# A change to a kernel

A Trainium2 kernel in Tile for eight cores. Each change is traced through the code before it is run; then its result is given, and at the end why.

## The inputs

From the reference program:

~~~python
D_MODEL = 1024
BATCH = 1
SEQ = 512
DEPTH = 1
DEC_BATCH = 1
DEC_SEQ = 256
PAST_LEN = 128
D_MIX = D_MODEL
ATTN_WIDTH = D_MIX // 2
POOL_WIDTH = D_MIX - ATTN_WIDTH
V_HEAD_DIM = 128
MLA_HEADS = ATTN_WIDTH // V_HEAD_DIM
QK_NOPE_DIM = 128
QK_ROPE_DIM = 64
QK_DIM = QK_NOPE_DIM + QK_ROPE_DIM
Q_LORA_RANK = 384
KV_LORA_RANK = 256
ROPE_THETA = 10000.0
Q_BLOCK = 128
POOL_WINDOWS = (2, 4, 8, 16)
N_POOL_GROUPS = len(POOL_WINDOWS)
POOL_CH = POOL_WIDTH // N_POOL_GROUPS
IN_WIDTH = Q_LORA_RANK + KV_LORA_RANK + QK_ROPE_DIM + POOL_WIDTH
N_GROUPS = 4
EXPERTS_PER_GROUP = 8
N_EXPERTS = N_GROUPS * EXPERTS_PER_GROUP
TOP_K = 2
EXPERT_HIDDEN = 256
EPS = 1e-6
kernel_name = "hymba_mla_pool_hmoe_encoder"
_drawn_inputs = setup_float32
def setup_float32(seed: int = 0) -> dict:
    key = jax.random.key(0)
    ks = jax.random.split(key, 22)
    f32 = jnp.float32
    def nrm(k, shape, fan_in):
        return jax.random.normal(k, shape, f32) * (fan_in ** -0.5)
    def gain(k, shape):
        return 1.0 + 0.1 * jax.random.normal(k, shape, f32)
    return {
        "x_prompt": jax.random.normal(ks[0], (BATCH, SEQ, D_MODEL), f32),
        "x_sample": jax.random.normal(ks[1], (DEC_BATCH, DEC_SEQ, D_MODEL), f32),
        "g_attn_norm": gain(ks[2], (DEPTH, D_MODEL)),
        "w_in": nrm(ks[3], (DEPTH, D_MODEL, IN_WIDTH), D_MODEL),
        "g_q_lat": gain(ks[4], (DEPTH, Q_LORA_RANK)),
        "g_kv_lat": gain(ks[5], (DEPTH, KV_LORA_RANK)),
        "w_uq": nrm(ks[6], (DEPTH, Q_LORA_RANK, MLA_HEADS * QK_DIM), Q_LORA_RANK),
        "w_ukv": nrm(ks[7], (DEPTH, KV_LORA_RANK, MLA_HEADS * (QK_NOPE_DIM + V_HEAD_DIM)), KV_LORA_RANK),
        "g_q_head": gain(ks[8], (DEPTH, QK_DIM)),
        "g_k_head": gain(ks[9], (DEPTH, QK_DIM)),
        "w_pool": nrm(ks[10], (DEPTH, N_POOL_GROUPS, POOL_CH, POOL_CH), POOL_CH),
        "pool_scale": gain(ks[11], (DEPTH, POOL_WIDTH)),
        "w_out": nrm(ks[12], (DEPTH, D_MIX, D_MODEL), D_MIX),
        "g_ffn_norm": gain(ks[13], (DEPTH, D_MODEL)),
        "w_group_router": nrm(ks[14], (DEPTH, D_MODEL, N_GROUPS), D_MODEL),
        "b_group_router": 0.01 * jax.random.normal(ks[15], (DEPTH, N_GROUPS), f32),
        "w_expert_router": nrm(ks[16], (DEPTH, D_MODEL, N_EXPERTS), D_MODEL),
        "b_expert_router": 0.01 * jax.random.normal(ks[17], (DEPTH, N_EXPERTS), f32),
        "w_gate": nrm(ks[18], (DEPTH, N_EXPERTS, D_MODEL, EXPERT_HIDDEN), D_MODEL),
        "w_up": nrm(ks[19], (DEPTH, N_EXPERTS, D_MODEL, EXPERT_HIDDEN), D_MODEL),
        "w_down": nrm(ks[20], (DEPTH, N_EXPERTS, EXPERT_HIDDEN, D_MODEL), EXPERT_HIDDEN),
    }
def setup_float32(seed=0):
    import zlib
    import numpy as np
    out = dict(_drawn_inputs(seed))
    spreads = {}
    factors = {'g_q_lat': 3.152,
     'g_q_head': 3.731,
     'g_k_head': 3.481,
     'b_group_router': 46.914,
     'b_expert_router': 4.928}
    for name, (base, spread) in spreads.items():
        noise = np.random.default_rng([zlib.crc32(name.encode()), seed]).standard_normal(out[name].shape)
        drawn = base * np.exp(spread * noise) if base else spread * noise
        out[name] = __import__('jax').numpy.asarray(drawn.astype(out[name].dtype))
    for name, factor in factors.items():
        out[name] = (out[name] * factor).astype(out[name].dtype)
    return out
def setup_inputs():
    return {k: jnp.asarray(v).astype(jnp.bfloat16) for k, v in setup_float32(0).items()}
~~~

## The kernel

This version passes the check below.

~~~python
import numpy as np
import ml_dtypes
import concourse.bass as bass
from concourse import mybir
BF = mybir.dt.bfloat16
HF = mybir.dt.float16
F32 = mybir.dt.float32
U32 = mybir.dt.uint32
ACT = mybir.ActivationFunctionType
ALU = mybir.AluOpType
AX = mybir.AxisListType
G8 = [list(range(8))]
EPS = 1e-6
CAP = 16
BIG = 1.0e30
def input_shard_spec():
    ax = ("core_a", "core_b", "hbm")
    return {
        "w_gate": (None, ax, None, None),
        "w_up": (None, ax, None, None),
        "w_down": (None, ax, None, None),
    }
def _tables():
    wins = (2, 4, 8, 16)
    band = np.zeros((8, 128, 4, 96), np.float32)
    rope = np.zeros((8, 96, 2, 64), np.float32)
    inv = 1.0 / (10000.0 ** (np.arange(0, 64, 2, dtype=np.float32) / 64))
    for c in range(8):
        pos = np.zeros(128, np.int64)
        seq = np.zeros(128, np.int64)
        pos[0:64] = c * 64 + np.arange(64)
        pos[64:96] = c * 32 + np.arange(32)
        seq[64:96] = 1
        pos[96:104] = c * 64 - 8 + np.arange(8)
        pos[104:112] = c * 64 + 64 + np.arange(8)
        pos[112:120] = c * 32 - 8 + np.arange(8)
        pos[120:128] = c * 32 + 32 + np.arange(8)
        seq[112:128] = 1
        for t in range(96):
            S = 512 if seq[t] == 0 else 256
            for g, w in enumerate(wins):
                lo = max(pos[t] - w // 2, 0)
                hi = min(pos[t] + (w - w // 2 - 1) + 1, S)
                sel = (seq == seq[t]) & (pos >= lo) & (pos < hi)
                band[c, sel, g, t] += 1.0 / (hi - lo)
                band[c, t, g, t] -= 1.0
        ang = pos[:96, None].astype(np.float32) * inv[None, :]
        rope[c, :, 0, :] = np.cos(np.concatenate([ang, ang], 1))
        rope[c, :, 1, :] = np.concatenate([-np.sin(ang), np.sin(ang)], 1)
    const = np.zeros((128, 272), np.float32)
    const[:, 0:128] = np.eye(128)
    t = np.arange(96)
    const[0:96, 128:224] = (t[:, None] < t[None, :]) - 100.0 * np.eye(96)
    const[:, 224:256] = np.arange(32)[None, :]
    const[:, 256:272] = np.arange(16)[None, :] - 100.0
    return band, rope, const
def kernel(tc, ins, outs):
    nc = tc.nc
    band, rope, const = _tables()
    bf = ml_dtypes.bfloat16
    percore = np.zeros((8, 128, 320), np.float32)
    percore[:, :, 0:192] = np.ascontiguousarray(band.reshape(8, 128, 384).astype(bf)).view(np.float32)
    percore[:, 0:96, 192:320] = rope.reshape(8, 96, 128)
    percore_d = nc.inline_tensor(percore.reshape(8 * 128, 320), name="percore_c")
    const_d = nc.inline_tensor(const.astype(np.float16), name="const_c")
    with tc.sbuf_pool(name="sb", bufs=1) as sb, \
         tc.tile_pool(name="ps", bufs=7, space=bass.MemoryType.PSUM) as ps, \
         tc.tile_pool(name="psw", bufs=1, space=bass.MemoryType.PSUM) as psw, \
         tc.manual_schedule():
        def S(shape, dt, name, tag=None):
            return sb.tile(shape, dt, name=name, tag=tag or name)
        def P(name, dt=F32):
            return ps.tile([128, 512 if dt == F32 else 1024], dt, name=name, tag="b")
        V, A, G, T = nc.vector, nc.scalar, nc.gpsimd, nc.tensor
        hot = S([128, 512], HF, "hot")
        V.memset(hot[:], 0.0)
        hotp = psw.tile([128, 512], F32, name="hotp")
        def warm(n):
            for _ in range(n):
                T.matmul(hotp[:], hot[:, 0:128], hot[:], start=True, stop=True)
        warm(8)
        pid = nc.sync.partition_id()
        win = ins["w_in"][0].rearrange("(k p) c -> p k c", p=128)
        w_kv = S([128, 8, 320], BF, "w_kv")
        w_q = S([128, 8, 384], BF, "w_q")
        w_u = S([128, 8, 512], BF, "w_u", "t8")
        ukv = S([128, 2, 1024], BF, "ukv")
        uq = S([128, 3, 768], BF, "uq")
        cst = S([128, 272], HF, "cst")
        idh, trit, iot = cst[:, 0:128], cst[0:96, 128:224], cst[:, 224:272]
        xb = S([128, 1024], BF, "xb")
        vec = S([32, 128], BF, "vec")
        ga = S([8, 128], BF, "ga")
        gb = S([8, 128], BF, "gb")
        pcb = S([128, 320], F32, "pcb")
        bandt = pcb[:, 0:192].bitcast(BF).rearrange("p (a b) -> p a b", a=4)
        ropec = pcb[0:96, 192:320].rearrange("p (a b) -> p a b", a=2)
        gr = S([96, 2, 64], BF, "gr")
        wpool = S([128, 4, 128], BF, "wpool")
        br = S([96, 40], BF, "br")
        wr = S([128, 8, 40], BF, "wr")
        mhalf = S([128, 4], F32, "mhalf")
        qTr = S([128, 2, 2, 96], HF, "qTr")
        wo = S([128, 8, 1024], BF, "wo", "t16")
        dum = S([1, 1], F32, "dum")
        G.memset(mhalf[:], -0.5)
        V.memset(gb[:], 0.0)
        V.memset(vec[:], 0.0)
        G.memset(br[:, 4:8], -BIG)
        G.memset(wr[:, :, 4:8], 0.0)
        G.memset(qTr[:], 0.0)
        xp, xs = ins["x_prompt"][0], ins["x_sample"][0]
        def row(q, t, r, n, ap):
            q.dma_start(out=t[r:r + n, :], in_=ap.rearrange("(k p) -> k p", p=128))
        A.dma_start(out=cst[:], in_=const_d[:, :])
        row(A, ga, 0, 8, ins["g_attn_norm"][0])
        row(G, gb, 0, 2, ins["g_kv_lat"][0])
        row(G, gb, 2, 3, ins["g_q_lat"][0])
        row(G, gb, 5, 1, ins["g_q_head"][0][0:128])
        row(G, gb, 6, 1, ins["g_k_head"][0][0:128])
        A.activation(dum[:], mhalf[0:1, 0:1], ACT.Exp)
        Y = nc.sync
        Y.dma_start(out=xb[0:64, :], in_=xp[bass.ds(pid * 64, 64), :])
        Y.dma_start(out=xb[64:96, :], in_=xs[bass.ds(pid * 32, 32), :])
        Y.dma_start(out=w_kv[:, 0:4, :], in_=win[:, 0:4, 384:704])
        Y.dma_start(out=w_kv[:, 4:8, :], in_=win[:, 4:8, 384:704])
        Y.dma_start(out=pcb[:], in_=percore_d[bass.ds(pid * 128, 128), :])
        Y.dma_start(out=ukv[:], in_=ins["w_ukv"][0].rearrange("(k p) c -> p k c", p=128))
        Y.dma_start(out=gr[:, 1, :], in_=ins["g_k_head"][0][128:192].partition_broadcast(96))
        Y.dma_start(out=w_q[:], in_=win[:, :, 0:384])
        Y.dma_start(out=gr[:, 0, :], in_=ins["g_q_head"][0][128:192].partition_broadcast(96))
        Y.dma_start(out=uq[:], in_=ins["w_uq"][0].rearrange("(k p) c -> p k c", p=128))
        Y.dma_start(out=xb[96:104, :], in_=xp[bass.ds(((pid + 7) & 7) * 64 + 56, 8), :])
        Y.dma_start(out=xb[104:112, :], in_=xp[bass.ds(((pid + 1) & 7) * 64, 8), :])
        Y.dma_start(out=xb[112:120, :], in_=xs[bass.ds(((pid + 7) & 7) * 32 + 24, 8), :])
        Y.dma_start(out=xb[120:128, :], in_=xs[bass.ds(((pid + 1) & 7) * 32, 8), :])
        for kk in range(2):
            row(Y, vec, 4 * kk, 4 + 4 * kk, ins["pool_scale"][0] if kk == 0 else ins["g_ffn_norm"][0])
        Y.dma_start(out=w_u[:], in_=win[:, :, 704:1216])
        def rsq(out, in_, n):
            r0 = 96 if in_.shape[0] == 32 else 0
            G.tensor_tensor(out=out, in0=in_, in1=mhalf[r0:r0 + in_.shape[0], 0:n], op=ALU.pow)
        kTg = S([128, 8, 576], HF, "kTg", "t9")
        vP = S([128, 4, 512], HF, "vP")
        vS = S([128, 2, 512], HF, "vS")
        catT = [S([128, 4, 96], HF, f"catT{j}") for j in range(2)]
        with tc.collective(replica_groups=G8, shared_outs=[vP[:], vS[:], kTg[:]], sems=2) as cc:
            idb = S([128, 128], BF, "idb")
            V.tensor_copy(idb[:], idh)
            gps = P("gps", BF)
            T.transpose(gps[:, 0:8], ga[:], idb[0:8, 0:8])
            gaT = S([128, 16], F32, "gaT")
            V.tensor_copy(gaT[:, 0:8], gps[:, 0:8])
            xT = S([128, 8, 128], HF, "xT")
            xps = P("xps", BF)
            for k in range(8):
                T.transpose(xps[:, k * 96:(k + 1) * 96], xb[0:96, k * 128:(k + 1) * 128], idb[0:96, 0:96])
            for k in range(2):
                V.tensor_tensor(
                    out=xT[:, 4 * k:4 * k + 4, 0:96], in0=xps[:, k * 384:k * 384 + 384].rearrange("p (k t) -> p k t", k=4),
                    in1=gaT[:, 4 * k:4 * k + 4].unsqueeze(2).to_broadcast([128, 4, 96]), op=ALU.mult)
            junk = S([128, 1024], BF, "junk", "jk")
            ssx = S([128, 1], F32, "ssx")
            vx = S([128, 1], F32, "vx")
            rx = S([128, 1], F32, "rx")
            evx = S([96, 1], F32, "evx")
            def xstat(r0, r1):
                A.activation(junk[r0:r1, :], xb[r0:r1, :], ACT.Square, accum_out=ssx[r0:r1, :])
                V.tensor_scalar(out=vx[r0:r1, :], in0=ssx[r0:r1, :], scalar1=1.0 / 1024, scalar2=EPS,
                                op0=ALU.mult, op1=ALU.add)
                rsq(rx[r0:r1, :], vx[r0:r1, :], 1)
            xstat(0, 96)
            V.tensor_scalar(out=evx[:], in0=vx[0:96, :], scalar1=EPS, scalar2=None, op0=ALU.mult)
            rA = S([96, 2, 64], F32, "rA")
            rB = S([96, 2, 64], F32, "rB")
            def ropetab(i):
                V.tensor_tensor(out=rA[:, i, :], in0=ropec[:, 0, :], in1=gr[:, i, :], op=ALU.mult)
                V.tensor_tensor(out=rB[:, i, 0:32], in0=ropec[:, 1, 0:32], in1=gr[:, i, 32:64], op=ALU.mult)
                V.tensor_tensor(out=rB[:, i, 32:64], in0=ropec[:, 1, 32:64], in1=gr[:, i, 0:32], op=ALU.mult)
            def latent_T(ps_, width, ncol, gcol, nm, pre):
                cn = S([96, width], HF, nm + "cn")
                (A.copy if nm == "cq" else V.tensor_copy)(cn[:], ps_[0:96, 0:width])
                jk = S([96, width], BF, nm + "jk")
                ss = S([96, 1], F32, nm + "ss")
                A.activation(jk[:], cn[:], ACT.Square, accum_out=ss[:])
                tp = P(nm + "tp", HF)
                for k in range(ncol):
                    T.transpose(tp[:, k * 96:(k + 1) * 96], cn[:, k * 128:(k + 1) * 128], idh[0:96, 0:96])
                warm(pre)
                cT = S([128, ncol, 96], HF, nm + "cT")
                V.tensor_tensor(
                    out=cT[:], in0=tp[:, 0:ncol * 96].rearrange("p (k t) -> p k t", k=ncol),
                    in1=gaT[:, gcol:gcol + ncol].unsqueeze(2).to_broadcast([128, ncol, 96]), op=ALU.mult)
                v = S([96, 1], F32, nm + "v")
                V.scalar_tensor_tensor(out=v[:], in0=ss[:], scalar=1.0 / width, in1=evx[:],
                                       op0=ALU.mult, op1=ALU.add)
                return cT, v
            warm(2)
            pkv = P("pkv")
            for k in range(8):
                T.matmul(pkv[0:96, 0:320], xT[:, k, 0:96], w_kv[:, k, :], start=(k == 0), stop=(k == 7))
            gbs = P("gbs", BF)
            T.transpose(gbs[:, 0:8], gb[:], idb[0:8, 0:8])
            V.tensor_copy(gaT[:, 8:16], gbs[:, 0:8])
            warm(3)
            ckT, vkv = latent_T(pkv, 256, 2, 8, "ckv", 3)
            rkv = S([96, 1], F32, "rkv")
            rsq(rkv[:], vkv[:], 1)
            kv = [P(f"kv{n}") for n in range(2)]
            for n in range(2):
                for k in range(2):
                    T.matmul(kv[n][0:96, :], ckT[:, k, :], ukv[:, k, n * 512:(n + 1) * 512],
                             start=(k == 0), stop=(k == 1))
            kr = S([96, 64], F32, "kr")
            V.tensor_scalar(out=kr[:], in0=pkv[0:96, 256:320], scalar1=rx[0:96, :], scalar2=None, op0=ALU.mult)
            jkr = S([96, 64], BF, "jkr")
            sskr = S([96, 1], F32, "sskr")
            A.activation(jkr[:], kr[:], ACT.Square, accum_out=sskr[:])
            ropetab(1)
            krr = S([96, 64], F32, "krr")
            krt = S([96, 64], F32, "krt")
            V.tensor_tensor(out=krt[:, 0:32], in0=kr[:, 32:64], in1=rB[:, 1, 0:32], op=ALU.mult)
            V.tensor_tensor(out=krt[:, 32:64], in0=kr[:, 0:32], in1=rB[:, 1, 32:64], op=ALU.mult)
            V.tensor_tensor(out=krr[:], in0=kr[:], in1=rA[:, 1, :], op=ALU.mult)
            V.tensor_tensor(out=krr[:], in0=krr[:], in1=krt[:], op=ALU.add)
            ivk = S([96, 1], F32, "ivk")
            V.tensor_scalar(out=ivk[:], in0=vkv[:], scalar1=192.0, scalar2=None, op0=ALU.mult)
            V.reciprocal(ivk[:], ivk[:])
            kre = S([96, 1], F32, "kre")
            V.tensor_scalar(out=kre[:], in0=sskr[:], scalar1=1.0 / 192, scalar2=EPS, op0=ALU.mult, op1=ALU.add)
            vown = S([96, 4, 128], HF, "vown")
            ksq = S([96, 4, 128], BF, "ksq")
            kss = S([96, 4], F32, "kss")
            kvr = S([96, 4], F32, "kvr")
            rk = S([96, 4], F32, "rk")
            rkn = S([96, 4], F32, "rkn")
            kvv = [kv[n][0:96].rearrange("p (h c) -> p h c", h=2) for n in range(2)]
            for n in range(2):
                hs = slice(2 * n, 2 * n + 2)
                A.activation(ksq[:, hs], kvv[n][:, :, 0:128], ACT.Square)
                V.tensor_reduce(out=kss[:, hs], in_=ksq[:, hs], axis=AX.X, op=ALU.add)
            V.tensor_scalar(out=kvr[:], in0=kss[:], scalar1=ivk[:], scalar2=kre[:], op0=ALU.mult, op1=ALU.add)
            rsq(rk[:], kvr[:], 4)
            for n in range(2):
                A.activation(vown[:, 2 * n:2 * n + 2], kvv[n][:, :, 128:256], ACT.Copy, scale=rkv[:])
            warm(2)
            pq = P("pq")
            for k in range(8):
                T.matmul(pq[0:96, 0:384], xT[:, k, 0:96], w_q[:, k, :], start=(k == 0), stop=(k == 7))
            V.tensor_scalar(out=rkn[:], in0=rk[:], scalar1=rkv[:], scalar2=None, op0=ALU.mult)
            kn = S([96, 768], HF, "kn")
            for h in (0, 2, 1, 3):
                if h < 2:
                    V.tensor_scalar(out=kn[:, h * 128:(h + 1) * 128], in0=kvv[0][:, h, 0:128],
                                    scalar1=rkn[:, h:h + 1], scalar2=None, op0=ALU.mult)
                else:
                    A.activation(kn[:, h * 128:(h + 1) * 128], kvv[1][:, h - 2, 0:128], ACT.Copy,
                                 scale=rkn[:, h:h + 1])
            V.tensor_tensor(out=kn[:, 512:768].rearrange("p (h c) -> p h c", h=4),
                            in0=krr[:].unsqueeze(1).to_broadcast([96, 4, 64]),
                            in1=rk[:].unsqueeze(2).to_broadcast([96, 4, 64]), op=ALU.mult)
            warm(3)
            ktp = P("ktp", HF)
            for j in range(6):
                T.transpose(ktp[:, j * 96:(j + 1) * 96], kn[:, j * 128:(j + 1) * 128], idh[0:96, 0:96])
            kTo = S([128, 576], HF, "kTo")
            V.tensor_copy(kTo[:], ktp[:, 0:576])
            vo2 = vown[:].rearrange("p h c -> p (h c)")
            i3 = cc.remote_dma_broadcast_einops(kTg[:], kTo[:], remote_sem=cc.sems[1], repeat="R p f -> S p R f")
            i1 = cc.remote_dma_broadcast_einops(vP[:], vo2[0:64, :], remote_sem=cc.sems[0],
                                                repeat="R (b a) f -> S (R a) b f", sizes={"b": 4})
            i2 = cc.remote_dma_broadcast_einops(vS[:], vo2[64:96, :], remote_sem=cc.sems[0],
                                                repeat="R (b a) f -> S (R a) b f", sizes={"b": 2})
            G.memset(wpool[0:1, :, 0:1], 0.0)
            Y.dma_start(out=wpool[:], in_=ins["w_pool"][0].rearrange("g c d -> c g d"))
            wov = ins["w_out"][0].rearrange("(k p) c -> p k c", p=128)
            for kk in (4, 6, 0, 2):
                Y.dma_start(out=wo[:, kk:kk + 2, :], in_=wov[:, kk:kk + 2, :])
            Y.dma_start(out=br[:, 0:4], in_=ins["b_group_router"][0].partition_broadcast(96))
            Y.dma_start(out=br[:, 8:40], in_=ins["b_expert_router"][0].partition_broadcast(96))
            Y.dma_start(out=wr[:, :, 0:4], in_=ins["w_group_router"][0].rearrange("(k p) c -> p k c", p=128))
            Y.dma_start(out=wr[:, :, 8:40], in_=ins["w_expert_router"][0].rearrange("(k p) c -> p k c", p=128))
            wg = [S([128, 8, 256], BF, f"wg{e}") for e in range(4)]
            wu = [S([128, 8, 256], BF, f"wu{e}") for e in range(4)]
            wd = [S([128, 2, 1024], BF, f"wd{e}") for e in range(4)]
            for e in range(4):
                Y.dma_start(out=wg[e][:], in_=ins["w_gate"][0, e].rearrange("(k p) c -> p k c", p=128))
                if e < 3:
                    Y.dma_start(out=wu[e][:], in_=ins["w_up"][0, e].rearrange("(k p) c -> p k c", p=128))
            cqT, vq = latent_T(pq, 384, 3, 10, "cq", 2)
            qp = [P(f"qp{n}") for n in range(2)]
            for n in range(2):
                for k in range(3):
                    T.matmul(qp[n][0:96, 0:384], cqT[:, k, :], uq[:, k, n * 384:(n + 1) * 384],
                             start=(k == 0), stop=(k == 2))
            ropetab(0)
            gqk = S([128, 1], F32, "gqk")
            V.tensor_tensor(out=gqk[:], in0=gaT[:, 13:14], in1=gaT[:, 14:15], op=ALU.mult)
            evq = S([96, 1], F32, "evq")
            V.tensor_scalar(out=evq[:], in0=vq[:], scalar1=192 * EPS, scalar2=None, op0=ALU.mult)
            xstat(96, 128)
            hps = P("hps", BF)
            for k in range(8):
                T.transpose(hps[:, k * 32:(k + 1) * 32], xb[96:128, k * 128:(k + 1) * 128], idb[96:128, 96:128])
            vps = P("vps", BF)
            T.transpose(vps[:, 0:32], vec[:], idb[0:32, 0:32])
            V.tensor_tensor(
                out=xT[:, :, 96:128], in0=hps[:, 0:256].rearrange("p (k t) -> p k t", k=8),
                in1=gaT[:, 0:8].unsqueeze(2).to_broadcast([128, 8, 32]), op=ALU.mult)
            vT = S([128, 32], F32, "vT")
            V.tensor_copy(vT[:], vps[:, 0:32])
            qsq = S([96, 4, 192], BF, "qsq")
            qss = S([96, 4], F32, "qss")
            qr = S([96, 4, 64], F32, "qr")
            qt = S([96, 4, 64], F32, "qt")
            qpv = [qp[n][0:96, 0:384].rearrange("p (h c) -> p h c", h=2) for n in range(2)]
            A.activation(qsq[:, 0:2, :], qpv[0], ACT.Square)
            V.tensor_reduce(out=qss[:, 0:2], in_=qsq[:, 0:2], axis=AX.X, op=ALU.add)
            for h in (2, 3):
                A.activation(qsq[:, h, :], qpv[1][:, h - 2], ACT.Square, accum_out=qss[:, h:h + 1])
            qv = S([96, 4], F32, "qv")
            V.tensor_scalar(out=qv[:], in0=qss[:], scalar1=evq[:], scalar2=None, op0=ALU.add)
            rq = S([96, 4], F32, "rq")
            rsq(rq[:], qv[:], 4)
            warm(1)
            pu = P("pu")
            for k in range(8):
                T.matmul(pu[:], xT[:, k, :], w_u[:, k, :], start=(k == 0), stop=(k == 7))
            warm(1)
            for n in range(2):
                hs = slice(2 * n, 2 * n + 2)
                V.tensor_tensor(out=qt[:, hs, 0:32], in0=qpv[n][:, :, 160:192],
                                in1=rB[:, 0, 0:32].unsqueeze(1).to_broadcast([96, 2, 32]), op=ALU.mult)
                V.tensor_tensor(out=qt[:, hs, 32:64], in0=qpv[n][:, :, 128:160],
                                in1=rB[:, 0, 32:64].unsqueeze(1).to_broadcast([96, 2, 32]), op=ALU.mult)
                V.tensor_tensor(out=qr[:, hs], in0=qpv[n][:, :, 128:192],
                                in1=rA[:, 0, :].unsqueeze(1).to_broadcast([96, 2, 64]), op=ALU.mult)
            V.tensor_tensor(out=qr[:], in0=qr[:], in1=qt[:], op=ALU.add)
            qn = S([96, 768], HF, "qn")
            for h in (0, 2, 1, 3):
                if h < 2:
                    V.tensor_scalar(out=qn[:, h * 128:(h + 1) * 128], in0=qpv[0][:, h, 0:128],
                                    scalar1=rq[:, h:h + 1], scalar2=None, op0=ALU.mult)
                else:
                    A.activation(qn[:, h * 128:(h + 1) * 128], qpv[1][:, h - 2, 0:128], ACT.Copy,
                                 scale=rq[:, h:h + 1])
            V.tensor_tensor(out=qn[:, 512:768].rearrange("p (h c) -> p h c", h=4), in0=qr[:],
                            in1=rq[:].unsqueeze(2).to_broadcast([96, 4, 64]), op=ALU.mult)
            qtp = P("qtp", HF)
            for j in range(6):
                T.transpose(qtp[:, j * 96:(j + 1) * 96], qn[:, j * 128:(j + 1) * 128], idh[0:96, 0:96])
            qT = S([128, 4, 96], HF, "qT")
            V.tensor_scalar(out=qT[:], in0=qtp[:, 0:384].rearrange("p (h t) -> p h t", h=4), scalar1=gqk[:],
                            scalar2=None, op0=ALU.mult)
            qrp = qtp[:, 384:576].rearrange("p (j t) -> p j t", j=2)
            V.tensor_copy(qTr[0:64, :, 0, :], qrp[0:64])
            V.tensor_copy(qTr[64:128, :, 1, :], qrp[64:128])
            ub = S([128, 512], HF, "ub")
            A.activation(ub[:], pu[:], ACT.Copy, scale=rx[:])
            dps = P("dps")
            for g in range(4):
                T.matmul(dps[:, g * 96:(g + 1) * 96], ub[:, g * 128:(g + 1) * 128], bandt[:, g, :],
                         start=True, stop=True)
            dT = S([128, 4, 96], HF, "dT")
            A.copy(dT[:], dps[:, 0:384].rearrange("p (g t) -> p g t", g=4))
            mps = P("mps")
            for g in range(4):
                T.matmul(mps[:, g * 96:(g + 1) * 96], wpool[:, g, :], dT[:, g, :], start=True, stop=True)
            V.tensor_tensor(out=catT[1][:], in0=mps[:, 0:384].rearrange("p (g t) -> p g t", g=4),
                            in1=vT[:, 0:4].unsqueeze(2).to_broadcast([128, 4, 96]), op=ALU.mult)
            wr32 = S([128, 8, 40], F32, "wr32")
            G.tensor_tensor(out=wr32[:], in0=wr[:], in1=vT[:, 4:12].unsqueeze(2).to_broadcast([128, 8, 40]),
                            op=ALU.mult)
            idf = S([96, 96], F32, "idf")
            A.copy(idf[:], idh[0:96, 0:96])
            cc.wait_inc(cc.sems[0], i1 + i2, acquire=[vP[:], vS[:]])
            cc.wait_inc(cc.sems[1], i3, acquire=[kTg[:]])
        xr = [S([128, 8, 256], HF, f"xr{j}") for j in range(2)]
        xg = [S([128, 8, 4, 64], HF, f"xg{j}") for j in range(2)]
        with tc.collective(replica_groups=G8, shared_outs=[xr[0][:], xr[1][:]], sems=2) as cc:
            def keys(blk, t0, nb):
                return kTg[:, :, blk * 96 + t0:blk * 96 + t0 + nb * 16].rearrange("p r (b a) -> p b r a", b=nb)
            sc = [P(f"sc{hp}") for hp in range(3)]
            for hp in range(2):
                for hh in range(2):
                    h = hp * 2 + hh
                    o = sc[hp][hh * 64:hh * 64 + 64, :].rearrange("p (b r a) -> p b r a", b=4, r=8)
                    T.matmul(o, qT[:, h, 0:64], keys(h, 0, 4), start=True, stop=False)
                    T.matmul(o, qTr[:, hp, hh, 0:64], keys(4 + hp, 0, 4), start=False, stop=True)
            for h in range(4):
                o = sc[2][h * 32:h * 32 + 32, 0:256].rearrange("p (b r a) -> p b r a", b=2, r=8)
                T.matmul(o, qT[:, h, 64:96], keys(h, 64, 2), start=True, stop=False, tile_position=(0, h * 32))
                T.matmul(o, qTr[:, h // 2, h % 2, 64:96], keys(4 + h // 2, 64, 2), start=False, stop=True,
                         tile_position=(0, h * 32))
            nks = (512, 512, 256)
            pr, sm = [], []
            def norm(j):
                rc_ = S([128, 1], F32, f"rc{j}")
                V.reciprocal(rc_[:], sm[j][:])
                V.tensor_scalar(out=pr[j][:], in0=pr[j][:], scalar1=rc_[:], scalar2=None, op0=ALU.mult)
            def smax(i):
                nm_ = S([128, 1], F32, f"mx{i}")
                V.tensor_reduce(out=nm_[:], in_=sc[i][:, 0:nks[i]], axis=AX.X, op=ALU.max, negate=True)
                pr.append(S([128, nks[i]], HF, f"pr{i}"))
                sm.append(S([128, 1], F32, f"sm{i}"))
                A.activation(pr[i][:], sc[i][:, 0:nks[i]], ACT.Exp, bias=nm_[:], accum_out=sm[i][:])
            PT = []
            def ptrans(i):
                nb = nks[i] // 128
                tp = P(f"ptp{i}", HF)
                for b in range(nb):
                    T.transpose(tp[:, b * 128:(b + 1) * 128], pr[i][:, b * 128:(b + 1) * 128], idh)
                pt = S([128, nb, 128], HF, f"pt{i}")
                (A.copy if i == 1 else V.tensor_copy)(pt[:], tp[:, 0:nb * 128].rearrange("p (b q) -> p b q", b=nb))
                PT.append(pt)
            mix = [P(f"mix{n}") for n in range(2)]
            def mixk(k):
                for n in range(2):
                    T.matmul(mix[n][0:96, :], catT[1][:, k, :], wo[:, 4 + k, n * 512:(n + 1) * 512],
                             start=False, stop=False)
            for n in range(2):
                T.matmul(mix[n][0:96, :], idb[0:96, 0:96], xb[0:96, n * 512:(n + 1) * 512], start=True, stop=False)
            mixk(0)
            mixk(1)
            smax(0)
            smax(1)
            norm(0)
            smax(2)
            norm(1)
            norm(2)
            ptrans(0)
            ptrans(1)
            mixk(2)
            ptrans(2)
            aps = [P(f"aps{j}") for j in range(2)]
            for h in range(4):
                for b in range(4):
                    T.matmul(aps[h // 2][:, (h % 2) * 96:(h % 2) * 96 + 64], vP[:, b, h * 128:(h + 1) * 128],
                             PT[h // 2][:, b, (h % 2) * 64:(h % 2) * 64 + 64], start=(b == 0), stop=(b == 3))
            for h in range(4):
                for b in range(2):
                    T.matmul(aps[h // 2][:, (h % 2) * 96 + 64:(h % 2) * 96 + 96], vS[:, b, h * 128:(h + 1) * 128],
                             PT[2][:, b, h * 32:h * 32 + 32], start=(b == 0), stop=(b == 1))
            mixk(3)
            V.tensor_copy(catT[0][:, 0:2], aps[0][:, 0:192].rearrange("p (h t) -> p h t", h=2))
            A.copy(catT[0][:, 2:4], aps[1][:, 0:192].rearrange("p (h t) -> p h t", h=2))
            for n in range(2):
                for k in range(4):
                    T.matmul(mix[n][0:96, :], catT[0][:, k, :], wo[:, k, n * 512:(n + 1) * 512],
                             start=False, stop=(k == 3))
            hf = [S([96, 512], F32, f"hf{n}") for n in range(2)]
            hss = [S([96, 1], F32, f"hss{n}") for n in range(2)]
            hjk = [S([96, 512], BF, f"hjk{n}") for n in range(2)]
            htp = [P(f"htp{n}") for n in range(2)]
            hT = S([128, 2, 4, 96], F32, "hT")
            V.tensor_copy(hf[0][:], mix[0][0:96, :])
            A.copy(hf[1][:], mix[1][0:96, :])
            for n in range(2):
                for k in range(4):
                    T.transpose(htp[n][:, k * 96:(k + 1) * 96], hf[n][:, k * 128:(k + 1) * 128], idf[:])
            A.activation(hjk[0][:], hf[0][:], ACT.Square, accum_out=hss[0][:])
            V.tensor_copy(hT[:, 0], htp[0][:, 0:384].rearrange("p (k t) -> p k t", k=4))
            V.scalar_tensor_tensor(out=hjk[1][:], in0=hf[1][:], scalar=1.0, in1=hf[1][:], op0=ALU.mult, op1=ALU.mult,
                                   accum_out=hss[1][:])
            A.copy(hT[:, 1], htp[1][:, 0:384].rearrange("p (k t) -> p k t", k=4))
            hv = S([96, 1], F32, "hv")
            V.tensor_tensor(out=hv[:], in0=hss[0][:], in1=hss[1][:], op=ALU.add)
            V.tensor_scalar(out=hv[:], in0=hv[:], scalar1=1.0 / 1024, scalar2=EPS, op0=ALU.mult, op1=ALU.add)
            rh = S([96, 1], F32, "rh")
            rsq(rh[:], hv[:], 1)
            hb = S([96, 1024], HF, "hb")
            for n in range(2):
                A.activation(hb[:, n * 512:(n + 1) * 512], hf[n][:], ACT.Copy, scale=rh[:])
            lps = P("lps")
            for k in range(8):
                T.matmul(lps[0:96, 0:40], hT[:, k // 4, k % 4, :], wr32[:, k, :], start=(k == 0), stop=(k == 7))
            lg = S([96, 40], F32, "lg")
            V.scalar_tensor_tensor(out=lg[:], in0=lps[0:96, 0:40], scalar=rh[:], in1=br[:],
                                   op0=ALU.mult, op1=ALU.add)
            gm = S([96, 8], F32, "gm")
            gi = S([96, 8], U32, "gi")
            V.max(gm[:], lg[:, 0:8])
            V.max_index(gi[:], gm[:], lg[:, 0:8])
            gmask = S([96, 4], F32, "gmask")
            V.tensor_scalar(out=gmask[:], in0=iot[0:96, 0:4], scalar1=gi[:, 0:1], scalar2=-BIG,
                            op0=ALU.not_equal, op1=ALU.mult)
            le = S([96, 32], F32, "le")
            V.tensor_tensor(out=le[:].rearrange("p (g e) -> p g e", g=4),
                            in0=lg[:, 8:40].rearrange("p (g e) -> p g e", g=4),
                            in1=gmask[:].unsqueeze(2).to_broadcast([96, 4, 8]), op=ALU.add)
            em = S([96, 8], F32, "em")
            ei = S([96, 8], U32, "ei")
            V.max(em[:], le[:])
            V.max_index(ei[:], em[:], le[:])
            oh0 = S([96, 32], HF, "oh0")
            V.tensor_scalar(out=oh0[:], in0=iot[0:96, 0:32], scalar1=ei[:, 0:1], scalar2=None, op0=ALU.is_equal)
            mk = S([96, 32], HF, "mk")
            V.scalar_tensor_tensor(out=mk[:], in0=iot[0:96, 0:32], scalar=ei[:, 1:2], in1=oh0[:],
                                   op0=ALU.is_equal, op1=ALU.add)
            warm(8)
            rps = P("rps")
            T.matmul(rps[0:96, 0:32], trit, mk[:], start=True, stop=True)
            sel = S([96, 32, CAP], HF, "sel")
            V.tensor_tensor(out=sel[:], in0=iot[0:96, 32:48].unsqueeze(1).to_broadcast([96, 32, CAP]),
                            in1=rps[0:96, 0:32].unsqueeze(2).to_broadcast([96, 32, CAP]), op=ALU.is_equal)
            warm(2)
            sel2 = sel[:].rearrange("p e i -> p (e i)")
            incs = []
            for k in range(8):
                gp = P(f"gp{k}")
                T.matmul(gp[:], hb[:, k * 128:(k + 1) * 128], sel2, start=True, stop=True)
                src = gp[:].rearrange("p (s c) -> p s c", s=8)
                dst = xg[k // 4][:, :, k % 4, :]
                if k % 2 == 0:
                    V.tensor_scalar(out=dst, in0=src, scalar1=vT[:, 4 + k:5 + k], scalar2=None, op0=ALU.mult)
                else:
                    A.activation(dst, src, ACT.Copy, scale=vT[:, 4 + k:5 + k])
                if k % 4 == 3:
                    incs.append(cc.remote_dma_broadcast_einops(
                        xr[k // 4][:], xg[k // 4][:].rearrange("p s k c -> p s (k c)"),
                        remote_sem=cc.sems[k // 4], rearrange="R p S f -> S p R f"))
            op = [P(f"op{n}") for n in range(2)]
            for n in range(2):
                T.matmul(op[n][0:96, :], idf[:], hf[n][:], start=True, stop=False)
            G.memset(wd[0][0:1, :, 0:1], 0.0)
            for e in range(4):
                Y.dma_start(out=wd[e][:], in_=ins["w_down"][0, e].rearrange("(k p) c -> p k c", p=128))
                if e == 0:
                    Y.dma_start(out=wu[3][:], in_=ins["w_up"][0, 3].rearrange("(k p) c -> p k c", p=128))
            for j in range(2):
                cc.wait_inc(cc.sems[j], incs[j], acquire=[xr[j][:]])
        d21 = S([96, 1], F32, "d21")
        V.tensor_tensor(out=d21[:], in0=em[:, 1:2], in1=em[:, 0:1], op=ALU.subtract)
        t21 = S([96, 1], F32, "t21")
        A.activation(t21[:], d21[:], ACT.Exp)
        ngm = S([96, 1], F32, "ngm")
        V.tensor_scalar(out=ngm[:], in0=gm[:, 0:1], scalar1=-1.0, scalar2=None, op0=ALU.mult)
        gex = S([96, 4], F32, "gex")
        gsum = S([96, 1], F32, "gsum")
        A.activation(gex[:], lg[:, 0:4], ACT.Exp, bias=ngm[:], accum_out=gsum[:])
        A.activation(dum[:], mhalf[0:1, 0:1], ACT.Silu)
        oh1 = S([96, 32], F32, "oh1")
        V.tensor_tensor(out=oh1[:], in0=mk[:], in1=oh0[:], op=ALU.subtract)
        cw = S([96, 32], F32, "cw")
        V.scalar_tensor_tensor(out=cw[:], in0=oh1[:], scalar=t21[:], in1=oh0[:],
                               op0=ALU.mult, op1=ALU.add)
        den = S([96, 1], F32, "den")
        V.scalar_tensor_tensor(out=den[:], in0=t21[:], scalar=1.0, in1=gsum[:], op0=ALU.add, op1=ALU.mult)
        w1 = S([96, 1], F32, "w1")
        V.reciprocal(w1[:], den[:])
        V.tensor_scalar(out=cw[:], in0=cw[:], scalar1=w1[:], scalar2=None, op0=ALU.mult)
        sw = S([96, 4, 8, CAP], HF, "sw")
        V.tensor_tensor(
            out=sw[:].rearrange("p e r i -> p r e i"), in0=sel[:].rearrange("p (r e) i -> p r e i", e=4),
            in1=cw[:].rearrange("p (r e) -> p r e", e=4).unsqueeze(3).to_broadcast([96, 8, 4, CAP]), op=ALU.mult)
        ys = S([128, 4, 1024], BF, "ys")
        yr = S([128, 4, 1024], BF, "yr")
        fo = S([96, 2, 512], BF, "fo")
        fa = [S([96, 8, 512], BF, f"fa{n}", ("t9", "t8")[n]) for n in range(2)]
        xrv = [xr[j][:].rearrange("p r (k e i) -> p r k e i", k=4, e=4) for j in range(2)]
        hps_ = [P(f"hp{e}") for e in range(4)]
        def gate_up(e, j, halves=(0, 1)):
            for half in halves:
                wt = (wg, wu)[half][e]
                for m in range(2):
                    c0 = half * 256 + m * 128
                    o = hps_[e][:, c0:c0 + 128].rearrange("p (r i) -> p r i", r=8)
                    for k in range(4):
                        T.matmul(o, wt[:, j * 4 + k, m * 128:(m + 1) * 128], xrv[j][:, :, k, e, :],
                                 start=(j == 0 and k == 0 and c0 == 0), stop=(j == 1 and k == 3 and c0 == 384))
        hid = [None] * 4
        def act(e):
            sg = S([128, 256], F32, f"sg{e}")
            A.activation(sg[:], hps_[e][:, 0:256], ACT.Silu)
            hid[e] = S([128, 256], BF, f"hid{e}")
            V.tensor_tensor(out=hid[e][:], in0=sg[:], in1=hps_[e][:, 256:512], op=ALU.mult)
        def down(e, cc):
            yp = [P(f"yp{e}{n}") for n in range(2)]
            for n in range(2):
                for m in range(2):
                    T.matmul(yp[n][:], hid[e][:, m * 128:(m + 1) * 128],
                             wd[e][:, m, n * 512:(n + 1) * 512], start=(m == 0), stop=(m == 1))
            V.tensor_copy(ys[:, e, 0:512], yp[0][:])
            A.copy(ys[:, e, 512:1024], yp[1][:])
            return cc.remote_dma_broadcast_einops(yr[:, e, :], ys[:, e, :], remote_sem=cc.sems[e],
                                                  rearrange="R (S i) f -> S (R i) f", sizes={"i": CAP})
        with tc.collective(replica_groups=G8, shared_outs=[yr[:], fa[0][:], fa[1][:]], sems=6) as cc:
            inc = [None] * 4
            for e in range(4):
                gate_up(e, 0, (0, 1) if e < 3 else (0,))
            swp = P("swp", HF)
            swv = sw[:].rearrange("p e r i -> p e (r i)")
            for e in range(4):
                T.transpose(swp[:, e * 96:(e + 1) * 96], swv[:, e], idh[0:96, 0:96])
            swT = S([128, 4, 96], HF, "swT")
            V.tensor_copy(swT[:], swp[:, 0:384].rearrange("p (e t) -> p e t", e=4))
            gate_up(0, 1)
            act(0)
            for e in range(4):
                if e < 3:
                    if e == 2:
                        gate_up(3, 0, (1,))
                    gate_up(e + 1, 1)
                    act(e + 1)
                inc[e] = down(e, cc)
            for e in range(4):
                cc.wait_inc(cc.sems[e], inc[e], acquire=[yr[:, e, :]])
            for e in range(4):
                for n in range(2):
                    T.matmul(op[n][0:96, :], swT[:, e, :], yr[:, e, n * 512:(n + 1) * 512],
                             start=False, stop=(e == 3))
            inc = []
            for n in range(2):
                (V.tensor_copy if n == 0 else A.copy)(fo[:, n, :], op[n][0:96, :])
                inc.append(cc.remote_dma_broadcast_einops(fa[n][:], fo[:, n, :], remote_sem=cc.sems[4 + n],
                                                          repeat="R p f -> S p R f"))
            for n in range(2):
                sl = slice(n * 512, (n + 1) * 512)
                cc.wait_inc(cc.sems[4 + n], inc[n], acquire=[fa[n][:]])
                nc.sync.dma_start(out=outs[0][0].rearrange("(r p) f -> p r f", r=8)[:, :, sl], in_=fa[n][0:64])
                nc.sync.dma_start(out=outs[1][0].rearrange("(r p) f -> p r f", r=8)[:, :, sl], in_=fa[n][64:96])
~~~

## The check

Each version is built for the chip and then run in the instruction-level simulator with its race detector on. The run must end, and the outputs must be finite and agree with the reference within bounds. A version can fail by a data race, a semaphore race, a deadlock, NaN or inf, wrong values, a read of memory that it has not written, or a refusal by the build. The simulator fills memory that was never written with NaN and refuses most reads of bytes that still belong to an earlier tile. Tile gives a tile its slot at its first write; tiles of one tag take their slots in the order in which the code first writes them, while other ready work may be reordered; a deadlock over slots is found when the kernel is built.

## Change 1, to the kernel above

~~~diff
--- before.py
+++ after.py
@@ -2,6 +2,11 @@
 import ml_dtypes
 import concourse.bass as bass
 from concourse import mybir
+from concourse.libnrt import (
+    PhysicalAddress,
+    get_dma_mask_from_physical,
+    logical_to_physical_core_id,
+)
 BF = mybir.dt.bfloat16
 HF = mybir.dt.float16
 F32 = mybir.dt.float32
@@ -609,13 +614,20 @@
                 for n in range(2):
                     T.matmul(op[n][0:96, :], swT[:, e, :], yr[:, e, n * 512:(n + 1) * 512],
                              start=False, stop=(e == 3))
-            inc = []
             for n in range(2):
                 (V.tensor_copy if n == 0 else A.copy)(fo[:, n, :], op[n][0:96, :])
-                inc.append(cc.remote_dma_broadcast_einops(fa[n][:], fo[:, n, :], remote_sem=cc.sems[4 + n],
-                                                          repeat="R p f -> S p R f"))
+            for arm in tc.SwitchCoreId([mybir.EngineType.Pool]):
+                rank = arm.logical % 8
+                cores = [logical_to_physical_core_id(arm.logical - rank + r, arm.node_id_4) for r in range(8)]
+                masks = [get_dma_mask_from_physical(c, cores[0]) for c in cores]
+                root = PhysicalAddress.from_phys(cores[0], node_id=arm.node_id_4)
+                for n in range(2):
+                    cc.remote_dma(fa[n][:, rank, :], fo[:, n, :], remote_sem=cc.sems[4 + n], pid=root.pnc,
+                                  routing_id=root.rid, dma_engine_mask=masks[rank])
+                if rank == 0:
+                    for n in range(2):
+                        cc.wait_inc(cc.sems[4 + n], sum(bin(m).count("1") for m in masks), acquire=[fa[n][:]])
             for n in range(2):
                 sl = slice(n * 512, (n + 1) * 512)
-                cc.wait_inc(cc.sems[4 + n], inc[n], acquire=[fa[n][:]])
                 nc.sync.dma_start(out=outs[0][0].rearrange("(r p) f -> p r f", r=8)[:, :, sl], in_=fa[n][0:64])
                 nc.sync.dma_start(out=outs[1][0].rearrange("(r p) f -> p r f", r=8)[:, :, sl], in_=fa[n][64:96])
~~~

### Trace

1. The hunks in order.
 - Imports: `PhysicalAddress`, `get_dma_mask_from_physical` and `logical_to_physical_core_id` are added. No buffer is touched.
 - `inc = []` and the two `remote_dma_broadcast_einops` calls from `fo[:, n, :]` into `fa[n]` are removed. They used `cc.sems[4]` and `cc.sems[5]`. The two copies of `op[n]` into `fo` stay.
 - A loop over `tc.SwitchCoreId([mybir.EngineType.Pool])` is added. In each arm `cc.remote_dma` sends `fo[:, n, :]` to `fa[n][:, rank, :]` at `pid=root.pnc`, with sems 4 and 5. Under `if rank == 0` there are two `cc.wait_inc` with `acquire=[fa[n][:]]`.
 - The unconditional `cc.wait_inc(cc.sems[4 + n], inc[n], acquire=[fa[n][:]])` is removed. The two output DMAs from `fa[n]` stay, outside the arms.

2. Names and order of the source. `fo` is `[96, 2, 512]` BF. `(V.tensor_copy if n == 0 else A.copy)(fo[:, n, :], op[n][0:96, :])` writes both halves before the switch, so n=0 is written by VectorE and n=1 by ScalarE. All 96 partitions and 512 columns that the sends read are written on every core. `inc` is still defined from `inc = [None] * 4` and is not used after the removed block. `arm`, `rank`, `cores`, `masks` and `root` are each bound before use. This closes on those lines.

3. Shapes. `fa[n]` is `[96, 8, 512]` BF, so `fa[n][:, rank, :]` is `[96, 512]`, as is `fo[:, n, :]`. Rank 0 fills column block 0, rank 3 block 3, rank 7 block 7. The eight blocks are disjoint and cover 0 to 7. The output view `rearrange("(r p) f -> p r f", r=8)` takes row r from block r, so on rank 0 the order is that of the old repeat `"R p f -> S p R f"`. No index is out of range.

4. Destination of the sends. `root` is built from `cores[0]` alone, in every arm. With `arm.logical` = 0, rank is 0 and `cores[0]` is logical core 0. With `arm.logical` = 3, rank is 3, `arm.logical - rank + 0` is 0, and the target is again core 0. With 7 it is again core 0. So all sixteen sends, eight ranks by two halves, land in the SBUF of rank 0. The removed broadcast carried an S axis in `"R p f -> S p R f"` and filled `fa` on each of the eight cores.

5. Semaphore values on rank 0. Does the wait count agree with what arrives? The wait is `sum(bin(m).count("1") for m in masks)`. Each rank sends with `masks[rank]`, once per n, to sem 4 or 5. If one increment arrives per engine of the mask, each sem receives exactly the sum over ranks 0 to 7. The body of `cc.remote_dma` is not printed, so whether its increment is one per mask bit is not settled here. The Trainium skill's DMA page says that each engine's last descriptor makes a strongly ordered +1 after its data, which fits a count of participating engines. The wait asks for the entire sum, so no partial set of completions meets it. No mismatch is seen in the printed lines.

6. Semaphores on ranks 1 to 7. Sems 4 and 5 there get no data increment, because every send has `pid=root.pnc`. Nothing waits on them either, as `if rank == 0:` guards both waits. Can those cores hang? No wait on sem 4 or 5 remains for them, so the hang closes at that `if`. Sems 0 to 3 and their waits are unchanged.

7. Reuse of the `fa` slots. `fa[0]` has tag `t9`, shared with `kTg`, and `fa[1]` has tag `t8`, shared with `w_u`. `kTg` is 8·576·2 = 9216 bytes per partition and `fa[0]` is 8·512·2 = 8192. `w_u` is 8·512·2 = 8192 and `fa[1]` is 8192. The slots fit and nothing grows. The last readers of `kTg` are the score matmuls, and the last readers of `w_u` are the `pu` matmuls. Both come long before the fourth collective, which names `fa[0][:]` and `fa[1][:]` in `shared_outs`. How it signals readiness to peers is not printed. On rank 0 no conflict is visible.

8. Now the reads that stay outside the arms. On every core the loop runs `nc.sync.dma_start(out=outs[0][0]..., in_=fa[n][0:64])` and the same with `fa[n][64:96]`. On rank 0 the acquire in its arm precedes them, after all eight blocks have landed. Who writes `fa[n]` on rank 1 before rank 1 reads it?
 - Before the change: the broadcast's S axis, followed by an unconditional `wait_inc`.
 - After it: the local send of rank 1 goes to rank 0, the sends of ranks 0 and 2 to 7 go there too, and no memset or copy in the kernel names `fa`.
 - So no byte of `fa[0]` or `fa[1]` on rank 1 is ever written under that name. The same holds for ranks 2 to 7.

9. Is the output DMA on those ranks skipped? `SwitchCoreId` covers only the body of `for arm in ...`. The last `for n in range(2):` is at the outer level of the collective and has no test of rank. The switch names only the Pool engine, while the DMA is issued from `nc.sync`. So rank 1 executes all four transfers, reading 96 partitions by 8 blocks by 512 columns of each `fa[n]`.

10. What do those bytes hold on rank 1? The `t9` slot held `kTg`, keys received in the first collective, in HF. The `t8` slot held `w_u`, BF weights loaded at the start. Nothing on rank 1 writes them under the name `fa`, so they still belong to the earlier tile. That is a read the check refuses: an earlier tile's data. Could the declaration in `shared_outs`, or the acquire traced in rank 0's arm, count as a write on all cores? It could satisfy dependency tracking at build time, but it moves no data into the memory of rank 1. If such bookkeeping let the read through, the outputs on seven cores would not be the result.

11. The remaining question is whether outputs of ranks 1 to 7 are looked at. The printed lines do not say. The refusal of an unwritten read is tied to the run of the kernel rather than to the comparison, and all eight cores run it. A lenient outcome is left open only if those cores are not checked at all.

12. Neighbours of the new instructions. The sends read `fo` after copies by VectorE and ScalarE, and Tile orders those. `op[0]` and `op[1]` are stopped at e=3 before they are copied. `fo` is not written again after the sends. Nothing further comes up.

13. Weighing. The gather on rank 0 is coherent: disjoint blocks, a full-count wait and an acquire before the output. On ranks 1 to 7 the unconditional output DMAs read `fa[0]` and `fa[1]`, which nothing fills there. That holds on every schedule and is met at the first `nc.sync.dma_start` from `fa[0][0:64]`. The forecast is a refused read of memory never written or still holding `kTg` or `w_u`. NaN or wrong values in the outputs of those cores come second, and a pass is left only if ranks other than 0 escape the check.

Verdict before the run: it reads memory that it has not written, or goes out of bounds (chance of passing: 22 in 100).

### Result

The version read memory that it had not written, or went out of bounds.

~~~text
concourse.bass_interp.WorkerFailure: Worker process crashed during simulation: 2 (exit code 1), 3 (exit code 1), 4 (exit code 1), 5 (exit code 1), 6 (exit code 1), 7 (exit code 1), 8 (exit code 1)
Worker 2 raised RuntimeError: Attempt to read data for sbuf tensor fa0_704 (id: 146) accessed memory that's potentially conflicting with
- kTg_167 (line 76, id: 26)
(The other workers' errors are in this exception's `raised`, and on stderr.)
~~~

## Trying a fix

Step 10 found it: Worker 2 (likely rank 1) reads `fa0_704` (id 146), whose `t9` bytes still belong to `kTg_167` (line 76, id 26). Only rank 0 receives data, so the output DMAs must run in its arm, on Pool, the engine that the switch names.

~~~diff
--- before.py
+++ after.py
@@ -628,6 +628,5 @@
                     for n in range(2):
                         cc.wait_inc(cc.sems[4 + n], sum(bin(m).count("1") for m in masks), acquire=[fa[n][:]])
-            for n in range(2):
-                sl = slice(n * 512, (n + 1) * 512)
-                nc.sync.dma_start(out=outs[0][0].rearrange("(r p) f -> p r f", r=8)[:, :, sl], in_=fa[n][0:64])
-                nc.sync.dma_start(out=outs[1][0].rearrange("(r p) f -> p r f", r=8)[:, :, sl], in_=fa[n][64:96])
+                        sl = slice(n * 512, (n + 1) * 512)
+                        G.dma_start(out=outs[0][0].rearrange("(r p) f -> p r f", r=8)[:, :, sl], in_=fa[n][0:64])
+                        G.dma_start(out=outs[1][0].rearrange("(r p) f -> p r f", r=8)[:, :, sl], in_=fa[n][64:96])
~~~

Every remaining read of `fa` follows the acquire on rank 0, after eight blocks arrive, so no core reads the earlier tile. The four stores use Pool, and no space is added. The main risk is that ranks 1 to 7 leave both outputs unwritten; if the check compares all cores, NaN or wrong values show next. The count of one increment per mask bit is a smaller risk. Chance of passing: 48 in 100.

The patched version passed the check.

The pass confirms that the refused read is gone: `fa` is read only in rank 0's arm, after its acquire. The patch cures the fault. It gives up any output from ranks 1 to 7, and the pass shows that the check accepts this. "must run in its arm" is too strong: sending every block to all eight cores would also supply the readers. The patched version was not run on a chip.

## Why change 1 failed

The rule is the check's: most reads of bytes that still belong to an earlier tile are refused, and a slot passes to a new tile at its first write. On ranks 1 to 7 nothing wrote data into `fa`, yet the output DMAs outside the switch read it there; naming `fa` in `shared_outs` moves no data into it. Before the change, the S axis of `repeat="R p f -> S p R f"` made every core a receiver, and the unconditional `cc.wait_inc` with `acquire=[fa[n][:]]` held each core's output DMAs until the data had come.

On a chip (not run) nothing would refuse the read. Rank 0 would have its full gather, and the others would output leftover bytes of `kTg` (from `fa[0]`) and of `w_u` (from `fa[1]`). Whether those outputs matter is not printed.

The trace in hindsight. The forecast was right. Steps 8 and 9 decided it: they ask who writes `fa[n]` on rank 1 and show that the output DMAs are outside the switch. Step 6 is false in "no wait on sem 4 or 5 remains for them": after the join, a reader of `fa[n]` waits for the largest count over the arms, and the join pads the other arms up to it. The padding, not the `if`, is why those cores do not hang there. Step 7 is false in "the fourth collective": the kernel opens three, and the third names `fa[0][:]` and `fa[1][:]`.

The result bears out step 10 for `fa[0]`: on worker 2 the bytes still belonged to `kTg`. Step 5 rested on the unprinted body of `cc.remote_dma`; the patched version keeps that count and passes. Step 11 left open whether the outputs of ranks 1 to 7 are looked at. In the patched version those ranks issue no output DMA, and the check still passes, so it does not need their stores.

To carry over. When a broadcast is replaced by sends to one core, check every read of the destination that still runs on all cores, and find who writes those bytes on the cores that no longer receive.
